# Second matmul of the first two row blocks: product 7 as a one-level product in block 0, sums moved to VectorE, and a new order of fill jobs and operand loads in block 1

A Trainium2 kernel in Tile, reviewed for correctness before it was run.

## The reference

~~~python
import numpy as np
def setup_inputs():
    batch, seq_len, hidden_dim = 8, 1024, 1024
    intermediate_dim = 4 * hidden_dim
    return {
        "x": np.random.randn(batch, seq_len, hidden_dim).astype(np.float32),
        "w1": np.random.randn(hidden_dim, intermediate_dim).astype(np.float32),
        "w2": np.random.randn(intermediate_dim, hidden_dim).astype(np.float32),
    }
def reference(x: np.ndarray, w1: np.ndarray, w2: np.ndarray) -> np.ndarray:
    h = x @ w1
    h = 0.5 * h * (1 + np.tanh(np.sqrt(2 / np.pi) * (h + 0.044715 * h ** 3)))
    return (h @ w2).astype(np.float32)
import numpy as _np_drawn
_drawn = setup_inputs
def setup_inputs():
    _np_drawn.random.seed(129880786)
    return _drawn()
~~~

## The kernel before

This version passed the check below.

Parts that the change does not touch are left out, as marked.

~~~python
from contextlib import ExitStack
import concourse.bass as bass
import concourse.tile as tile
from concourse import bass_utils, mybir
from concourse.masks import make_identity
from concourse._compat import with_exitstack
F32 = mybir.dt.float32
DT = mybir.dt.float16
GT = mybir.dt.float16
GELU = mybir.ActivationFunctionType.Gelu_apprx_tanh
ADD = mybir.AluOpType.add
SUB = mybir.AluOpType.subtract
P = 128
W_TERM = {1: "11", 2: "21", 3: "22"}
W_SUM = {5: ("12", SUB, "11"), 6: ("22", SUB, 5), 7: ("22", SUB, "12"), 4: ("21", SUB, 6)}
S_TERM = {1: "11", 2: "12", 4: "22"}
S_SUM = {7: ("11", SUB, "21"), 6: ("22", SUB, 7), 5: ("21", ADD, "22"), 3: ("12", SUB, 6)}
SUMS = tuple(W_SUM)
BLOCKS = ("11", "21", "12", "22")
STEPS = (1, 2, 6, 5, 7, 3, 4)
GROUPS = ((1, 5), ("s1", "s5"), (2, "s2"), (6, 7), (3, "s3"), (4,))
MADE_HALF = 3
ROOM = (("11", 4), ("11", 8), ("11", 12), ("22", 4), ("22", 8), ("22", 12), ("21", 4), ("21", 8), ("21", 12))
PAIR = """
m11 m36' m15 g111' z32' m21 h40' z11 c1 g221' m51 m37' g210' m55 z33' m25 c5 m12 z34' m16 z51
h41' z12 m56 g211' m17 z52 m32' m13 z13 m33' a0 d' m52 m57 m53 g120' z21 m14 h60 p0 z53 e20 a1
m54 s0 m34' p1 m26 m31 e21 m35 g121' h61 z22 z31 e30 m27 m22 s1 m23 h70 z23 g110 e31 z24 h71 u0
m24 g220 u1
""".split()
X_SUMS = """
0z11:35 0z13:15 0z21:55 0z53:36 0a1:56 0m22:37 1m51:57 1m55:16 1m25:17 1z12:54 1m56:14 1h60:34
""".split()
SPLIT_IN_M1 = (2, 3)
def slots(table):
    return {(int(k[0]), int(k[1])): v.split() for k, v in (row.split(":") for row in table.split(";"))}
DEEP = ((7, 4), (1, 2, 7, 4))
DEEP_STEPS = (1, 5, 6, 2, 7, 3, 4)
FILL = (
    slots("""10:g60 p15;11:g61 p16;12:g62 p17;13:g63
    ;20:g50 w50 w51;21:g51 w52;22:w53 g52;23:g53 p14
    ;50:w60 w61;51:w62 w63;52:g30 g31;53:g32 g33
    ;60:w70 w71;61:w72 w73;62:w40 w41;63:w42 w43
    ;30:p75 s75;31:p76 s77;32:s76 p77;33:s73 p74
    ;70:p45 X5;71:p46 s45;72:s47;73:p47 X7;74:p44;75:s46 X6;76:s43
    ;40:q5;41:q6 X3;42:q7;43:q4""".replace("\n    ", "")),
    slots("""10:s25;11:s27;12:g60;13:s26 g61;14:s23;15:g62;16:g63
    ;20:g50;21:g51;22:g52;23:g53;24:w60;25:w61
    ;50:w62 w63;51:p55 p56;52:g30 g31;53:g32 g33
    ;60:p57 p54;61:p65 p66;62:p67 p64;63:s75
    ;30:s77;31:s76;32:s73
    ;70:x5;71:x7;72:s45;73:x6;74:s47;75:x3;76:s46
    ;40:s43;42:i2;43:i3""".replace("\n    ", "")),
)
FILL_2 = slots("""00:a46 a45
    ;41:a43;42:a17;43:a16;44:a15;45:a13;46:i2
    ;11:g611 g612;12:g621 g622;13:a27;14:a26;15:a25;16:a23
    ;21:g511 g521;22:g512 g522;23:a57;24:a56;25:a55;26:a53
    ;51:g311 g312;52:g321 g322;53:a67;54:a66;55:a65;56:a63
    ;61:n5;63:a77;64:a76;65:a75;66:a73;67:n7
    ;71:y11 y12;72:y21 y22;73:a37;74:a36 w11;75:a35 w12;76:a33 w21;77:w22
    ;31:z11 z12;32:z21 z22;36:n6;37:n3""".replace("\n    ", ""))
@with_exitstack
def kernel_body(
# ... lines 64 to 69 left out
):
# ... lines 71 to 73 left out
    T, H = x2.shape
    _, I = w1.shape
    _, O = w2.shape
    SB = 1024
    HT = SB // 2
    NSB = T // SB
    KH = H // P // 2
    NI = I // P // 2
    OH = O // 2
    NQ = HT // P
    QC = 4
    QW = QC * P
    HALF = QC * OH // 2
    up = ctx.enter_context(tc.tile_pool(name="up", bufs=26))
    gp = ctx.enter_context(tc.tile_pool(name="gp", bufs=1))
    gcp = ctx.enter_context(tc.tile_pool(name="gcp", bufs=4))
    tp = ctx.enter_context(tc.tile_pool(name="tp", bufs=10))
    consts = ctx.enter_context(tc.tile_pool(name="consts", bufs=1))
    dram = ctx.enter_context(tc.tile_pool(name="dram", bufs=1, space=bass.MemoryType.DRAM))
    xdram = ctx.enter_context(tc.tile_pool(name="xdram", bufs=2, space=bass.MemoryType.DRAM))
    pp = ctx.enter_context(tc.tile_pool(name="pp", bufs=8, space=bass.MemoryType.PSUM))
    w1v = w1.rearrange("(k p) (b i) -> b p k i", p=P, b=2)
    w2v = w2.rearrange("(a c p) (b o) -> b a p c o", a=2, p=P, b=2)
    w1_d = {
        (q, ks): dram.tile([P, 2, len(ks), KH * 2 * P], DT, name=f"w1_d{q}_{n}")
        for q in range(NI // QC)
        for n, ks in enumerate(GROUPS + (("12",),))
    }
    in_d = {m: dram.tile([P, 4, NI // 2, OH // 2], DT, name=f"in_d{m}") for m in range(1, 8)}
    w2_d = {
        (k, m): dram.tile([P, 2, 2, HALF], DT, name=f"w2_d{k}_{m}")
# ... lines 105 to 108 left out
    def psum():
        return pp.tile([P, HT], F32, name="ps")
    def temp():
        return tp.tile([P, HT], F32, name="tmp")
    def unit(rows, cols):
        return up.tile([P, rows, cols], DT, name="u")
    def tt(out, in0, in1, op, pin=False):
        i = nc.vector.tensor_tensor(out=out, in0=in0, in1=in1, op=op)
        if pin:
# ... lines 118 to 128 left out
    def flat(t):
        return t.rearrange("p a b -> p (a b)")
    def load_in_order(out, in_, **kw):
        return tc.keep_in_program_order(nc.sync.dma_start(out=out, in_=in_, **kw))
    def act_copy(out, in_):
        tc.keep_in_program_order(nc.scalar.copy(out=out, in_=in_))
    def pool_copy(out, in_):
        pool_last[0] = nc.gpsimd.tensor_copy(out=out, in_=in_)
    pool_last = [None]
    def columns(t, c, n=1):
# ... lines 139 to 141 left out
    def cast_in(dst, src, cast, staged=False, view=lambda st: st):
        if staged:
            st = up.tile([P] + list(src.shape[1:]), F32, name="u")
        else:
            st = gcp.tile([P] + list(src.shape[1:]), F32, name="gc")
        load_in_order(st, src)
        cast(out=dst, in_=view(st))
    class MadeQuad:
        def __init__(self, q, first, store):
# ... lines 151 to 153 left out
            if not first:
                for b in ("12", "11", "22", "21"):
                    nc.sync.dma_start(out=halves(self.raw[b]), in_=w1_at(q, term.get(b, b)))
        def load(self):
            for b, t in self.raw.items():
                k0 = (int(b[0]) - 1) * KH
# ... lines 160 to 167 left out
        def load_cols(self, b, c, n, cast):
            cs = slice(c * P, (c + n) * P)
            kn = 2 * KH // n
            staged = []
            for k in range(0, 2 * KH, kn):
                st = gcp.tile([P, kn, n * P], F32, name="gc")
                load_in_order(st, w1v[b, :, k:k + kn, cs])
                staged.append((k, st, cast[k // KH] if isinstance(cast, tuple) else cast))
            def casts():
                for k, st, cast in staged:
                    for a in range(k // KH, (k + kn) // KH):
                        tc.keep_in_program_order(cast(
                            out=columns(self.raw[f"{a + 1}{b + 1}"], c, n),
                            in_=st[:, a * KH - k:(a + 1) * KH - k, :],
                        ))
            return casts
        def sum(self, m, cols=None, pin=False):
            if m not in self.ops:
                self.ops[m] = self.raw["12"] if m == 7 and not self.first else unit(2 * KH, 2 * P)
            u, op, v = W_SUM[m]
            out, in0, in1 = (
                t if cols is None else columns(t, *cols)
                for t in (self.ops[m], *(self.ops[b] if isinstance(b, int) else self.raw[b] for b in (u, v)))
            )
            tt(out, in0, in1, op, pin)
            if self.store:
                nc.gpsimd.dma_start(out=w1_at(self.q, m), in_=halves(self.ops[m]))
        def inner_sums(self, m, engine=nc.vector):
            t = self.ops[m].rearrange("p (h k c) (e n) -> p h k c e n", h=2, k=2, e=2)
            s = up.tile([P, 2, 4, 2, P], DT, name="u")
            def operand(b):
                if isinstance(b, int):
                    return s[:, :, list(S_SUM).index(b)]
                return t[:, :, int(b[1]) - 1, :, int(b[0]) - 1, :]
            for j, (u, op, v) in S_SUM.items():
                tc.keep_in_program_order(
                    engine.tensor_tensor(out=operand(j), in0=operand(u), in1=operand(v), op=op)
                )
            nc.gpsimd.dma_start(
                out=w1_at(self.q, f"s{m}"),
                in_=s.rearrange("p h j c n -> p h (j c n)"),
            )
        def chunk(self, m, c):
            return columns(self.ops[m], c % QC)
        def keep_raw(self):
            for b, t in self.raw.items():
                load_in_order(w1_at(self.q, term.get(b, b)), halves(t))
    class StoredHalf:
        def __init__(self, i, room=()):
            q, h = divmod(i, 2)
            self.ops, self.sums = {}, {}
            self.room = list(room)
            for ks in GROUPS:
# ... lines 221 to 225 left out
                elif 0 < i < MADE_HALF:
                    two = self.two(ks)
                if two is not None:
                    nc.sync.dma_start(
                        out=two[:, :len(ks)].rearrange("p e n -> p (e n)"),
                        in_=w1_d[q, ks][:, h].rearrange("p e n -> p (e n)"),
                    )
        def two(self, ks):
            two = self.room.pop(0) if self.room else up.tile([P, 2, KH * 2 * P], DT, name="u")
            for e, m in enumerate(ks):
                if isinstance(m, str):
                    self.sums[int(m[1])] = two[:, e].rearrange("p (j c n) -> p j c n", j=4, c=2)
                else:
                    self.ops[m] = two[:, e].rearrange("p (k n) -> p k n", k=KH)
            return two
        def make(self):
            s = self.two(("s1", "s5")).rearrange("p e (j c n) -> p e j c n", j=4, c=2)
            t = self.both.rearrange("p e (k c r n) -> p e k c r n", k=2, c=2, r=2)
            def operand(b):
                if isinstance(b, int):
                    return s[:, :, list(S_SUM).index(b)]
                return t[:, :, int(b[1]) - 1, :, int(b[0]) - 1, :]
            for j, (u, op, v) in S_SUM.items():
                tc.keep_in_program_order(
                    nc.gpsimd.tensor_tensor(out=operand(j), in0=operand(u), in1=operand(v), op=op)
                )
        def chunk(self, m, c):
            return self.ops[m][:, :, c % 2 * P:(c % 2 + 1) * P]
    class XOps(dict):
        def __init__(self, blocks):
            self.blocks = blocks
            self.inner = {}
            for m, b in S_TERM.items():
                self[m] = blocks[b]
        def make(self, m, cols=slice(None), pin=False, engine=None):
            u, op, v = {5: ("21", ADD, "22"), 7: ("11", SUB, "21"), 6: ("22", SUB, 7), 3: ("12", SUB, 6)}[m]
            if m not in self:
                self[m] = self.blocks["21"] if m == 7 else unit(KH, HT)
            in0, in1 = (self[b] if isinstance(b, int) else self.blocks[b] for b in (u, v))
            if engine is not None:
                tc.keep_in_program_order(
                    engine.tensor_tensor(out=self[m], in0=in0, in1=in1, op=op)
                )
                return
            tt(self[m][:, :, cols], in0[:, :, cols], in1[:, :, cols], op, pin)
        def make_inner(self, m):
            self.inner[m] = up.tile([P, 4, 2, HT // 2], DT, name="u")
            for j in W_SUM:
                self.inner_sum(m, j)
        def inner_sum(self, m, j):
            if m not in self.inner:
                self.inner[m] = gcp.tile([P, 4, 2, HT // 2], DT, name="gc")
            def operand(b):
                if isinstance(b, int):
                    return self.inner[m][:, SUMS.index(b)]
                k, t = int(b[0]) - 1, int(b[1]) - 1
                return self[m][:, 2 * k:2 * k + 2, t * HT // 2:(t + 1) * HT // 2]
            u, op, v = W_SUM[j]
            tt(operand(j), operand(u), operand(v), op, True)
    def x_blocks():
        return {b: unit(KH, HT) for b in ("22", "21", "12", "11")}
    def keep_clock(bank, n):
        for _ in range(n):
            tc.keep_in_program_order(
                nc.tensor.matmul(bank, lhsT=idle[:, :P], rhs=idle, start=True, stop=True)
            )
    class First:
        def __init__(self):
            self.identity = consts.tile([P, P], DT, name="identity")
            make_identity(nc, self.identity)
            self.idle = psum()
            keep_clock(self.idle, 7)
            self.xs = XOps(x_blocks())
            self.rows = {}
            for q in range(NQ):
                self.load(0, q)
            self.quad = MadeQuad(0, True, False)
            casts = [self.quad.load_cols(b, 0, 2, nc.vector.tensor_copy) for b in range(2)]
            for q in range(NQ):
                self.load(1, q)
            for q in range(NQ):
                self.cast(0, q)
                self.transpose(0, q)
                keep_clock(self.idle, 2)
            for cast in casts:
                cast()
            self.more = [self.quad.load_cols(b, 2, 2, nc.scalar.copy) for b in range(2)]
        def load(self, a, q):
            r0 = a * HT + q * P
            self.rows[a, q] = up.tile([P, 2, HT], F32, name="u")
            load_in_order(flat(self.rows[a, q]), x2[r0:r0 + P, :])
        def cast(self, a, q):
            xn = tp.tile([P, 2, HT], DT, name="tmp")
            tc.keep_in_program_order(nc.vector.tensor_copy(out=xn, in_=self.rows[a, q]))
            self.rows[a, q] = xn
        def transpose(self, a, q):
            xn = self.rows[a, q]
            for k in (1, 0):
                ps = pp.tile([P, 2 * HT], DT, name="ps")[:, :HT]
                for j in range(KH):
                    tc.keep_in_program_order(nc.tensor.matmul(
                        ps[:, j * P:(j + 1) * P],
                        lhsT=xn[:, k, j * P:(j + 1) * P],
# ... lines 329 to 339 left out
        def pair(self, gelu):
            def plain(bank, a, b, c, part=None):
                cols = slice(None) if part is None else slice(part * HT // 2, (part + 1) * HT // 2)
                for r in (1, 2):
                    w = columns(self.quad.raw[f"{r}{b}"], c)
                    for k in range(KH):
# ... lines 346 to 350 left out
                        ))
            def sums(h):
                for m in ("x5", "w5", "x7", "x6", "w6", "x3"):
                    if m[0] == "x":
# ... lines 355 to 379 left out
    def x_cast(s, after, rows=range(0, SB, P), xb=None):
        if xb is None:
            xb = xdram.tile([SB, H], DT, name="xb")
# ... lines 383 to 385 left out
        return xb
    def x_cast_paced(s, g_chunk, q, xb, pin=False):
        mark = nc.gpsimd.tensor_copy(out=pace, in_=g_chunk[:, :2])
        if pin:
            tc.keep_in_program_order(mark)
        return x_cast(s, mark, range(q * P, (q + 2) * P, P), xb)
    def x_transpose(xb, dma, blocks=None, which=range(4)):
        blocks = blocks or x_blocks()
        for b, t in [list(blocks.items())[i] for i in which]:
# ... lines 395 to 412 left out
    def gelu_into(out, src):
        gelu_last[0] = nc.scalar.activation(out=out, in_=src, func=GELU)
        tc.keep_in_program_order(gelu_last[0])
    def difference(g, j, engine=nc.vector):
        if j >= 0:
            cs = slice(2 * j, 2 * j + 2)
# ... lines 419 to 421 left out
    def g_tile(b):
        return gp.tile([P, NI, HT], GT, name=f"g{b}")
    def g_tiles():
        return {b: g_tile(b) for b in ("11", "12", "21", "22")}
    def room(g, at):
        for b, c in at:
            t = g[b][:, c:c + KH, :].rearrange("p c n -> p (c n)")
            yield t.rearrange("p (e n) -> p e n", e=2)
    def matmul1(xs, sb, quads, start=None, tail=None):
# ... lines 431 to 452 left out
        for j in range(NI // 2):
# ... lines 454 to 497 left out
            half = (len(jobs) + 1) // 2
            if start is not None and j == 1:
                rest = jobs[2:]
                half, jobs = 2, [lambda m=m: quads[0].sum(m, (2, 2), True) for m in (7, 4)] + jobs[:2]
            elif start is not None and j == 2:
                half, jobs = 2, rest
            if sb == 1:
# ... lines 505 to 510 left out
            if end:
# ... lines 512 to 514 left out
                gelu("11", cs[1], a[1])
                if tail is not None:
                    tail(g)
                for h in range(2):
                    five(h)
                for h in range(2):
                    seven(h)
                    gelu("22", cs[h], p5[h])
                    three(h)
                for h in range(2):
                    product(banks_a[h], source, xs, 4, cs[h], False)
                    gelu("21", cs[h], banks_a[h])
                for h in range(2):
                    add(t[h], banks_c[h])
                    gelu("12", cs[h], t[h])
            else:
# ... lines 531 to 540 left out
                    gelu("11", cs[h], a[h])
                three(0)
                three(1)
                seven(0)
                seven(1)
                for h in range(2):
                    gelu("22", cs[h], p5[h])
                for h in range(2):
                    add(t[h], banks_c[h])
                late = (source, cs, banks_a, t)
            for job in jobs[half:]:
                job()
            if sb == 1 and j == 0:
                for m in (2, 3, 1, 5):
                    quads[0].inner_sums(m, nc.gpsimd)
            if sb == 1 and j < 2 * len(SPLIT_IN_M1):
                splits = split_in_m1(SPLIT_IN_M1[j // 2], j % 2)
            if sb == 1 and j > 4:
                for q in {5: (0,), 6: (1,), 7: (2, 3)}[j]:
                    nxt["xb"] = x_cast_paced(sb + 1, g["11"][:, 2 * j + 1, :], 2 * q, nxt.get("xb"))
        difference(g, NI // 2 - 1)
        return g, nxt.get("xb")
    left, right = slice(0, HT // 2), slice(HT // 2, HT)
    class Pair:
        def __init__(self, j, source, xs, g):
            self.j, self.source, self.xs, self.g = j, source, xs, g
            self.whole = (1, 5) if j == 0 else ()
# ... lines 568 to 579 left out
        def part(self, m, i):
            h, cols = {5: (1, right), 2: (0, left), 3: (0, right)}.get(i, (1, left))
            b = {1: "a", 5: "c", 2: "b", 3: "d"}[m]
            first = h == 1 and (b, 1) not in self.banks
            out = self.bank(b, h)[:, cols]
            ops, xs = self.source.ops[m], self.xs
            for k in range(2):
# ... lines 587 to 589 left out
                else:
                    w = self.source.sums[m][:, list(S_SUM).index(i), k, :]
                if i in W_TERM:
                    o, t = (int(d) - 1 for d in W_TERM[i])
                    x = xs[m][:, 2 * o + k, t * HT // 2:(t + 1) * HT // 2]
                else:
                    x = xs.inner[m][:, SUMS.index(i), k, :]
                tc.keep_in_program_order(nc.tensor.matmul(
                    out, lhsT=w, rhs=x, start=first and k == 0, stop=k == 1,
                    skip_group_check=not first,
                ))
        def run(self, key):
            kind, m, i = key[0], int(key[1:2] or 0), int(key[2:3] or 0)
            bank, temp = self.bank, self.temp
# ... lines 604 to 608 left out
            elif kind == "h":
                self.half(m, i, False)
            elif kind in "cz" and m in self.whole:
                pass
            elif kind == "c":
                act_copy(temp("c", m)[:, left], bank("a" if m == 1 else "c", 1)[:, right])
            elif kind == "z" and m in (1, 5):
                b = "a" if m == 1 else "c"
# ... lines 617 to 639 left out
            else:
                b, h = key[1:3], int(key[3])
                src = temp("p", h) if b == "22" else bank({"11": "b", "21": "a", "12": "d"}[b], h)
                gelu_into(self.g[b][:, 2 * self.j + h, :], src)
    def matmul1_late(xs, sb, quads, g):
        n = NI // 2
        nxt = {}
# ... lines 647 to 696 left out
    class Deep:
        def __init__(self, m, t, pieces, sums=None):
            self.m, self.pieces = m, pieces
            self.x, self.s = {b: inner_block(t, b) for b in BLOCKS}, {}
            self.y = {} if sums is None else sums
            self.banks, self.copies = {}, {}
        def make(self, j, pool):
            u, op, v = S_SUM[j]
            if pool is up:
                self.s[j] = up.tile([P, NI // 2, HT // 2], GT, name="u")
            else:
                self.s[j] = gcp.tile([P, NI // 2, HT // 2], GT, name="gc")
            in0, in1 = (self.s[t] if isinstance(t, int) else self.x[t] for t in (u, v))
            tt(self.s[j], in0, in1, op, True)
        def load(self, steps):
            for j in steps:
                self.y[j] = unit(NI // 2, OH // 2)
# ... lines 714 to 719 left out
                else:
                    load_in_order(self.y[j], in_d[self.m][:, SUMS.index(j)])
        def moving(self, j, c):
            if j in self.y:
                return self.y[j][:, c, :]
            k, b = (int(d) - 1 for d in W_TERM[j])
            return chunks(self.pieces()[2 * k + c // QC])[:, b, c % QC, :]
        def bank(self, q):
            if q not in self.banks:
                self.banks[q] = psum()
            return self.banks[q]
        def step(self, j, i):
            h, cols = {5: (1, right), 2: (0, left), 3: (0, right)}.get(j, (1, left))
            bank = self.bank(2 * h + i)
            t = self.x[S_TERM[j]] if j in S_TERM else self.s[j]
            for c in range(NI // 2):
                tc.keep_in_program_order(nc.tensor.matmul(
                    bank[:, cols],
                    lhsT=t[:, c, i * P:(i + 1) * P],
                    rhs=self.moving(j, c),
                    start=(j == 1 and c == 0),
                    stop=(c == NI // 2 - 1),
                    skip_group_check=j != 1,
                ))
            low = self.banks[2 + i]
            if j == 1:
                act_copy(self.bank(i)[:, left], low[:, left])
            elif j == 5:
                if not self.copies:
                    t = temp()
                    self.copies.update({0: t[:, left], 1: t[:, right]})
                act_copy(self.copies[i], low[:, right])
            elif j == 6:
                tt(self.bank(i)[:, right], self.copies[i], low[:, left], ADD, True)
            elif j == 7:
                tt(low[:, right], self.copies[i], low[:, left], ADD, True)
    def matmul2_made(sb, g, keep_w1, xb, early=None):
        raw = {b: [] for b in BLOCKS}
        sums = {}
        def bring(b, cast, staged):
            for q in range(NI // QC):
                t = unit(2, HALF)
                raw[b].append(t)
                if sb:
                    load_in_order(t, w2_at(q, term.get(b, b)))
                    continue
                for j in range(0, QC, 2):
                    c = q * QC + j
                    cast_in(
                        chunks(t)[:, :, j:j + 2, :],
                        w2v[int(b[1]) - 1, int(b[0]) - 1, :, c:c + 2, :],
                        cast,
                        staged,
                        view=lambda st: st.rearrange("p c (o n) -> p o c n", o=2),
                    )
                if q == 0 and keep_w1 is not None and b == "11":
                    keep_w1()
        def keep(b):
            if sb == 0:
                for q in range(NI // QC):
                    load_in_order(w2_at(q, term.get(b, b)), raw[b][q])
        over = {6: "11", 7: "12", 4: "21"}
        def make(m, q, engine=nc.vector):
            if m not in sums:
                sums[m] = raw[over[m]] if m in over else [unit(2, HALF) for _ in range(NI // QC)]
            u, op, v = W_SUM[m]
            in0, in1 = (sums[b][q] if isinstance(b, int) else raw[b][q] for b in (u, v))
            tc.keep_in_program_order(
                engine.tensor_tensor(out=sums[m][q], in0=in0, in1=in1, op=op)
            )
            if sb != (m in DEEP[0]):
                n = 1 if q < 2 else 2
                nc.gpsimd.dma_start(out=w2_at(q, m)[:, :n], in_=sums[m][q][:, :n])
        def pieces(m):
            return raw[W_TERM[m]] if m in W_TERM else sums[m]
        def rows(t, q):
            return t[:, :, q * P:(q + 1) * P]
        operands = {1: "11", 2: "12", 4: "22", 7: "21", 5: "11", 3: "12"}
        splits, made = {}, {}
        for m in (1, *SUMS):
            made[m] = {}
            splits[m] = split_jobs(m, lambda m=m: pieces(m), made[m])
        s2, a, p5, t6, at, v = {}, {}, {}, {}, {}, []
        deep = {}
        for m in DEEP[sb]:
            if m == 1 and early is not None:
                deep[m] = early
                early.pieces = lambda: raw["11"]
            else:
                deep[m] = Deep(m, g[operands[m]], lambda m=m: pieces(m), None if sb else made[m])
        def half_of(q):
            return v[q // 2][:, q % 2, :]
        def run(key):
            for job in FILL[sb].get(key, ()):
                kind, m, n = job[0], int(job[1]), int(job[2:] or 0)
                if kind == "g" and m == 6:
                    s2[n] = gcp.tile([P, NI, P], GT, name="gc")
                    tt(s2[n], rows(g["22"], n), rows(g["21"], n), SUB, True)
                elif kind == "g" and m == 5:
                    tt(rows(g["11"], n), s2[n], rows(g["11"], n), ADD, True)
                elif kind == "g":
                    tt(rows(g["12"], n), rows(g["12"], n), s2[n], SUB, True)
                elif kind == "w":
                    make(m, n)
                elif kind == "p":
                    splits[m][SUMS.index(n)]()
                elif kind == "s":
                    deep[m].make(n, up if m == 2 else gcp)
                elif kind == "x":
                    xs.make(m, pin=True)
                elif kind == "X":
                    xs.make(m, engine=nc.gpsimd)
                elif kind == "q":
                    quad.sum(m, pin=True)
                else:
                    xs.make_inner(m)
        def post(m, q, bank):
            if m in (1, 5, 6):
                t = {1: a, 5: p5, 6: t6}[m]
                t[q] = temp()
                act_copy(t[q], bank)
                if m == 6:
                    if q % 2 == 0:
                        v.append(up.tile([P, 2, OH], F32, name="u"))
                    act_copy(half_of(q), bank)
            elif m == 7:
                t = half_of(q)
                tt(t, t, bank, ADD, True)
                tt(p5[q], p5[q], t, ADD, True)
                store(sb, "22", q, p5[q])
            elif m == 4:
                t = half_of(q)
                tt(t, t, bank, ADD, True)
                store(sb, "21", q, t)
            else:
                t = {2: a, 3: t6}[m][q]
                tt(t, t, bank, ADD, True)
                at[q] = store(sb, {2: "11", 3: "12"}[m], q, t)
        bring("11", pool_copy, False)
        if sb:
            deep[1].load((5, 6))
            bring("12", None, True)
            deep[1].load((7, 4))
            for q in range(NI // QC):
                make(5, q, nc.gpsimd)
            bring("21", None, False)
        else:
            bring("21", pool_copy, False)
            bring("12", act_copy, True)
        keep("11")
        banks = {"a": [], "c": []}
        def events(m, q):
            nonlocal xs, xb, quad
            if (m, q) == (1, 0) and sb:
                deep[2].load((5, 6))
            if (m, q) == (1, 3) and sb:
                deep[2].load((7, 4))
            if (m, q) == (2, 0) and sb:
                bring("22", None, False)
            if (m, q) == (5, 0) and sb == 0:
                xb = x_cast(sb + 1, nc.gpsimd.tensor_copy(out=pace, in_=p5[0][:, :2]))
            if (m, q) == ((5, 0) if sb else (6, NQ - 1)):
                xs = XOps(x_transpose(xb, load_in_order))
                keep("22")
            if (m, q) == (6, 0) and sb:
                deep[7].load(DEEP_STEPS)
            if (m, q) == (7, 0) and sb:
                deep[4].load(DEEP_STEPS)
            if (m, q) == (3, NQ - 1) and sb == 0:
                quad = MadeQuad(0, False, True)
            if (m, q) == (4, 0) and sb:
                quad = StoredHalf(0)
            if (m, q) == (1, NQ - 1) and sb == 0:
                sums[5] = [unit(2, HALF) for _ in range(NI // QC)]
                for t in sums[5]:
                    act_copy(t[:, 0, :1], warm)
                bring("22", act_copy, True)
                keep("21")
                keep("12")
            run((m, q))
        xs = quad = None
        for m, name, first in (
            (1, "a", True), (2, None, True), (5, "c", True), (6, "a", False),
            (3, "c", False), (7, None, True), (4, None, True),
        ):
            if m in deep:
                d = deep[m]
                for n, j in enumerate(DEEP_STEPS):
                    for i in range(2):
                        d.step(j, i)
                        if j in (3, 4):
                            post(m, i if j == 3 else 2 + i, d.banks[i if j == 3 else 2 + i])
                    events(m, n)
                if name is not None:
                    banks[name] = [d.banks[q] for q in range(NQ)]
                continue
            for q in range(NQ):
                if name is None:
                    bank = psum()
                else:
                    if first:
                        banks[name].append(psum())
                    bank = banks[name][q]
                matmuls2(bank, s2[q] if m == 6 else rows(g[operands[m]], q), pieces(m), first)
                post(m, q, bank)
                events(m, q)
        return xs, [quad]
    def split_jobs(m, pieces, t):
        def operand(v, h):
            if isinstance(v, int):
                return t[v][:, h * QC:(h + 1) * QC, :]
            k, b = int(v[0]) - 1, int(v[1]) - 1
            return chunks(pieces()[2 * k + h])[:, b]
        def make(n):
            u, op, v = W_SUM[n]
            t[n] = unit(NI // 2, OH // 2)
            for h in range(2):
                tt(t[n][:, h * QC:(h + 1) * QC, :], operand(u, h), operand(v, h), op, True)
            nc.gpsimd.dma_start(out=in_d[m][:, SUMS.index(n)], in_=t[n])
        return [lambda n=n: make(n) for n in SUMS]
    def split_in_m1(m, h):
        raw, t = [], {}
        for k in range(2):
            raw.append(gcp.tile([P, 2, HALF], DT, name="gc"))
            q = 2 * k + h
            load_in_order(raw[k], w2_at(q, m))
        def make(i, n):
            u, op, v = W_SUM[n]
            if i % 2 == 0:
                t["two"] = gcp.tile([P, 2, HALF], DT, name="gc")
# ... lines 950 to 952 left out
            )
            tt(t[n], in0, in1, op, True)
            nc.gpsimd.dma_start(
                out=in_d[m][:, i, h * QC:(h + 1) * QC, :].rearrange("p c n -> p (c n)"), in_=t[n]
            )
        return [lambda i=i, n=n: make(i, n) for i, n in enumerate(SUMS)]
    def inner_block(t, b):
        a, k = int(b[0]) - 1, int(b[1]) - 1
        return t[:, k * NI // 2:(k + 1) * NI // 2, a * HT // 2:(a + 1) * HT // 2]
    def quarter(acc, b):
        a, o = int(b[0]) - 1, int(b[1]) - 1
        return acc[a][:, :, o * OH // 2:(o + 1) * OH // 2]
    def pair(t):
        return t.rearrange("p (i n) -> p i n", i=2)
    class Inner:
        def __init__(self, m, t, rows=lambda a, t: None, part=lambda b, t: None, base=None):
            self.m, self.rows, self.part, self.base = m, rows, part, base
            self.x, self.s, self.y = {b: inner_block(t, b) for b in BLOCKS}, {}, {}
        def load(self, steps=STEPS):
            for j in steps:
                if j in self.y:
# ... lines 974 to 985 left out
        def make(self, j, engine=nc.vector):
            u, op, v = S_SUM[j]
            self.s[j] = gcp.tile([P, NI // 2, HT // 2], GT, name="gc")
# ... lines 989 to 1040 left out
    def half():
        return up.tile([P, 2, OH], F32, name="u")
    def matmul2(sb, g, early, nxt):
# ... lines 1044 to 1057 left out
        def add(o, m, b):
            t = quarter(into[o], b)
            tt(t, t, quarter(into[m], b), ADD, True)
        def run(key):
            for job in FILL_2.get(key, ()):
                kind, m, b = job[0], int(job[1]), job[-2:]
# ... lines 1064 to 1112 left out
    idle = consts.tile([P, HT], DT, name="idle")
    nc.vector.memset(idle, 0.0)
    warm = consts.tile([P, 1], F32, name="warm")
    pace = consts.tile([P, 2], DT, name="pace")
# ... lines 1117 to 1134 left out
_INS = ['x', 'w1', 'w2']
_OUTS = [((8, 1024, 1024), 'float32')]
def kernel(**inputs):
# ... lines 1138 to 1144 left out
    for name in _INS:
# ... lines 1146 to 1149 left out
        args.append(nc.dram_tensor(f"in_{name}_dram", a.shape, _mybir.dt.from_np(a.dtype), kind="ExternalInput").ap())
    for i, (shape, dtype) in enumerate(_OUTS):
        dt = _mybir.dt.from_np(_np.dtype(dtype))
        args.append(nc.dram_tensor(f"out_{i}_dram", shape, dt, kind="ExternalOutput").ap())
# ... lines 1154 to 1159 left out
~~~

## The change

In the first row block, only product 4 is still computed with the inner Strassen level. Product 7 becomes a plain product accumulated into the banks that already hold products 1 and 6. The sums that ran on GpSimd (x sums, inner w1 sums, w2 sum 5) move to VectorE at chosen points of the fill tables. In the second row block the w2 blocks and the inner operands of products 7 and 4 are loaded earlier, so that the in-order sync queue keeps ahead of TensorE.

~~~diff
--- before.py
+++ after.py
@@ -32,23 +32,25 @@
 """.split()
 SPLIT_IN_M1 = (2, 3)
 def slots(table):
     return {(int(k[0]), int(k[1])): v.split() for k, v in (row.split(":") for row in table.split(";"))}
-DEEP = ((7, 4), (1, 2, 7, 4))
+DEEP = ((4,), (1, 2, 7, 4))
+SPLIT_IN_M2 = (7, 4)
 DEEP_STEPS = (1, 5, 6, 2, 7, 3, 4)
 FILL = (
     slots("""10:g60 p15;11:g61 p16;12:g62 p17;13:g63
     ;20:g50 w50 w51;21:g51 w52;22:w53 g52;23:g53 p14
     ;50:w60 w61;51:w62 w63;52:g30 g31;53:g32 g33
-    ;60:w70 w71;61:w72 w73;62:w40 w41;63:w42 w43
-    ;30:p75 s75;31:p76 s77;32:s76 p77;33:s73 p74
-    ;70:p45 X5;71:p46 s45;72:s47;73:p47 X7;74:p44;75:s46 X6;76:s43
-    ;40:q5;41:q6 X3;42:q7;43:q4""".replace("\n    ", "")),
-    slots("""10:s25;11:s27;12:g60;13:s26 g61;14:s23;15:g62;16:g63
-    ;20:g50;21:g51;22:g52;23:g53;24:w60;25:w61
-    ;50:w62 w63;51:p55 p56;52:g30 g31;53:g32 g33
-    ;60:p57 p54;61:p65 p66;62:p67 p64;63:s75
-    ;30:s77;31:s76;32:s73
+    ;60:w40 w41;61:w42 w43;62:p45 p46;63:p47 p44
+    ;30:w70 w71;31:w72 w73;32:p75 p76;33:p77 s45
+    ;70:p74;71:s47 x5;72:s46;73:s43 x7
+    ;40:x6;41:x3;42:q5;43:q6;44:q7;45:q4;46:i2 i3 i1 i5""".replace("\n    ", "")),
+    slots("""00:w50 w51 w52 w53
+    ;10:s25;11:s27;12:s26 g60;13:s23;14:g61;15:g62;16:g63
+    ;20:g50;21:g51;22:g52;23:g53;24:w60
+    ;50:w61 w62;51:w63 p55;52:g30 g31;53:g32 g33
+    ;60:p56 p57;61:p54 p65;62:p66 p67;63:p64
+    ;30:s75;31:s77;32:s76;33:s73
     ;70:x5;71:x7;72:s45;73:x6;74:s47;75:x3;76:s46
     ;40:s43;42:i2;43:i3""".replace("\n    ", "")),
 )
 FILL_2 = slots("""00:a46 a45
@@ -191,19 +193,17 @@
             )
             tt(out, in0, in1, op, pin)
             if self.store:
                 nc.gpsimd.dma_start(out=w1_at(self.q, m), in_=halves(self.ops[m]))
-        def inner_sums(self, m, engine=nc.vector):
+        def inner_sums(self, m):
             t = self.ops[m].rearrange("p (h k c) (e n) -> p h k c e n", h=2, k=2, e=2)
             s = up.tile([P, 2, 4, 2, P], DT, name="u")
             def operand(b):
                 if isinstance(b, int):
                     return s[:, :, list(S_SUM).index(b)]
                 return t[:, :, int(b[1]) - 1, :, int(b[0]) - 1, :]
             for j, (u, op, v) in S_SUM.items():
-                tc.keep_in_program_order(
-                    engine.tensor_tensor(out=operand(j), in0=operand(u), in1=operand(v), op=op)
-                )
+                tt(operand(j), operand(u), operand(v), op, True)
             nc.gpsimd.dma_start(
                 out=w1_at(self.q, f"s{m}"),
                 in_=s.rearrange("p h j c n -> p h (j c n)"),
             )
@@ -256,18 +256,13 @@
             self.blocks = blocks
             self.inner = {}
             for m, b in S_TERM.items():
                 self[m] = blocks[b]
-        def make(self, m, cols=slice(None), pin=False, engine=None):
+        def make(self, m, cols=slice(None), pin=False):
             u, op, v = {5: ("21", ADD, "22"), 7: ("11", SUB, "21"), 6: ("22", SUB, 7), 3: ("12", SUB, 6)}[m]
             if m not in self:
                 self[m] = self.blocks["21"] if m == 7 else unit(KH, HT)
             in0, in1 = (self[b] if isinstance(b, int) else self.blocks[b] for b in (u, v))
-            if engine is not None:
-                tc.keep_in_program_order(
-                    engine.tensor_tensor(out=self[m], in0=in0, in1=in1, op=op)
-                )
-                return
             tt(self[m][:, :, cols], in0[:, :, cols], in1[:, :, cols], op, pin)
         def make_inner(self, m):
             self.inner[m] = up.tile([P, 4, 2, HT // 2], DT, name="u")
             for j in W_SUM:
@@ -549,11 +544,8 @@
                     add(t[h], banks_c[h])
                 late = (source, cs, banks_a, t)
             for job in jobs[half:]:
                 job()
-            if sb == 1 and j == 0:
-                for m in (2, 3, 1, 5):
-                    quads[0].inner_sums(m, nc.gpsimd)
             if sb == 1 and j < 2 * len(SPLIT_IN_M1):
                 splits = split_in_m1(SPLIT_IN_M1[j // 2], j % 2)
             if sb == 1 and j > 4:
                 for q in {5: (0,), 6: (1,), 7: (2, 3)}[j]:
@@ -778,17 +770,15 @@
             if sb == 0:
                 for q in range(NI // QC):
                     load_in_order(w2_at(q, term.get(b, b)), raw[b][q])
         over = {6: "11", 7: "12", 4: "21"}
-        def make(m, q, engine=nc.vector):
+        def make(m, q):
             if m not in sums:
                 sums[m] = raw[over[m]] if m in over else [unit(2, HALF) for _ in range(NI // QC)]
             u, op, v = W_SUM[m]
             in0, in1 = (sums[b][q] if isinstance(b, int) else raw[b][q] for b in (u, v))
-            tc.keep_in_program_order(
-                engine.tensor_tensor(out=sums[m][q], in0=in0, in1=in1, op=op)
-            )
-            if sb != (m in DEEP[0]):
+            tt(sums[m][q], in0, in1, op, True)
+            if sb != (m in SPLIT_IN_M2):
                 n = 1 if q < 2 else 2
                 nc.gpsimd.dma_start(out=w2_at(q, m)[:, :n], in_=sums[m][q][:, :n])
         def pieces(m):
             return raw[W_TERM[m]] if m in W_TERM else sums[m]
@@ -798,18 +788,20 @@
         splits, made = {}, {}
         for m in (1, *SUMS):
             made[m] = {}
             splits[m] = split_jobs(m, lambda m=m: pieces(m), made[m])
-        s2, a, p5, t6, at, v = {}, {}, {}, {}, {}, []
+        s2, a, p5, t6, at, v = {}, {}, {}, {}, {}, {}
         deep = {}
         for m in DEEP[sb]:
             if m == 1 and early is not None:
                 deep[m] = early
                 early.pieces = lambda: raw["11"]
             else:
                 deep[m] = Deep(m, g[operands[m]], lambda m=m: pieces(m), None if sb else made[m])
         def half_of(q):
-            return v[q // 2][:, q % 2, :]
+            if q % 2 not in v:
+                v[q % 2] = up.tile([P, 2, OH], F32, name="u")
+            return v[q % 2][:, q // 2, :]
         def run(key):
             for job in FILL[sb].get(key, ()):
                 kind, m, n = job[0], int(job[1]), int(job[2:] or 0)
                 if kind == "g" and m == 6:
@@ -826,27 +818,29 @@
                 elif kind == "s":
                     deep[m].make(n, up if m == 2 else gcp)
                 elif kind == "x":
                     xs.make(m, pin=True)
-                elif kind == "X":
-                    xs.make(m, engine=nc.gpsimd)
                 elif kind == "q":
                     quad.sum(m, pin=True)
+                elif sb:
+                    xs.make_inner(m)
                 else:
-                    xs.make_inner(m)
+                    quad.inner_sums(m)
         def post(m, q, bank):
             if m in (1, 5, 6):
                 t = {1: a, 5: p5, 6: t6}[m]
                 t[q] = temp()
                 act_copy(t[q], bank)
-                if m == 6:
-                    if q % 2 == 0:
-                        v.append(up.tile([P, 2, OH], F32, name="u"))
+                if m == 6 and 7 in deep:
                     act_copy(half_of(q), bank)
             elif m == 7:
-                t = half_of(q)
-                tt(t, t, bank, ADD, True)
-                tt(p5[q], p5[q], t, ADD, True)
+                if m in deep:
+                    t = half_of(q)
+                    tt(t, t, bank, ADD, True)
+                    tt(p5[q], p5[q], t, ADD, True)
+                else:
+                    act_copy(half_of(q), bank)
+                    tt(p5[q], p5[q], bank, ADD, True)
                 store(sb, "22", q, p5[q])
             elif m == 4:
                 t = half_of(q)
                 tt(t, t, bank, ADD, True)
@@ -856,36 +850,39 @@
                 tt(t, t, bank, ADD, True)
                 at[q] = store(sb, {2: "11", 3: "12"}[m], q, t)
         bring("11", pool_copy, False)
         if sb:
-            deep[1].load((5, 6))
             bring("12", None, True)
-            deep[1].load((7, 4))
-            for q in range(NI // QC):
-                make(5, q, nc.gpsimd)
+            deep[1].load((5, 6, 7, 4))
             bring("21", None, False)
+            run((0, 0))
         else:
             bring("21", pool_copy, False)
             bring("12", act_copy, True)
         keep("11")
         banks = {"a": [], "c": []}
         def events(m, q):
             nonlocal xs, xb, quad
-            if (m, q) == (1, 0) and sb:
-                deep[2].load((5, 6))
-            if (m, q) == (1, 3) and sb:
-                deep[2].load((7, 4))
-            if (m, q) == (2, 0) and sb:
-                bring("22", None, False)
+            if sb:
+                if (m, q) == (1, 0):
+                    deep[2].load((5, 6))
+                elif (m, q) == (1, 3):
+                    deep[2].load((7, 4))
+                elif (m, q) == (1, 6):
+                    bring("22", None, False)
+                elif (m, q) == (5, 0):
+                    deep[7].load(DEEP_STEPS)
+                    xs = XOps(x_transpose(xb, load_in_order, which=range(2)))
+                    deep[4].load(DEEP_STEPS[:3])
+                    x_transpose(xb, load_in_order, xs.blocks, range(2, 4))
+                elif (m, q) == (7, 0):
+                    deep[4].load(DEEP_STEPS[3:])
             if (m, q) == (5, 0) and sb == 0:
                 xb = x_cast(sb + 1, nc.gpsimd.tensor_copy(out=pace, in_=p5[0][:, :2]))
-            if (m, q) == ((5, 0) if sb else (6, NQ - 1)):
+            if (m, q) == (5, NQ - 1) and sb == 0:
+                keep("22")
+            if (m, q) == (6, NQ - 1) and sb == 0:
                 xs = XOps(x_transpose(xb, load_in_order))
-                keep("22")
-            if (m, q) == (6, 0) and sb:
-                deep[7].load(DEEP_STEPS)
-            if (m, q) == (7, 0) and sb:
-                deep[4].load(DEEP_STEPS)
             if (m, q) == (3, NQ - 1) and sb == 0:
                 quad = MadeQuad(0, False, True)
             if (m, q) == (4, 0) and sb:
                 quad = StoredHalf(0)
@@ -899,9 +896,9 @@
             run((m, q))
         xs = quad = None
         for m, name, first in (
             (1, "a", True), (2, None, True), (5, "c", True), (6, "a", False),
-            (3, "c", False), (7, None, True), (4, None, True),
+            (3, "c", False), (7, None if 7 in deep else "a", 7 in deep), (4, None, True),
         ):
             if m in deep:
                 d = deep[m]
                 for n, j in enumerate(DEEP_STEPS):
~~~

## The check

The check is the build for the chip, then a run in the instruction-level simulator with its race detector on. The run must end, and the outputs must be finite and agree with the reference within bounds. The ways it can end:

A. it passes
B. a data race: two accesses to the same memory (SBUF, PSUM or DRAM) that nothing orders, a PSUM bank conflict among them
C. a semaphore race: a wait that different increments can meet, or an increment or clear that is not ordered with a wait and can change what the wait sees
D. deadlock or hang: instructions wait on each other for ever, whether the build finds the cycle, the simulator stops, or the run times out
E. NaN or inf turns up in an output or on the way
F. wrong values: finite, but they differ from the reference by more than the check allows
G. a read of memory that was never written or still holds another tile's data, or an access out of bounds
H. the build refuses the kernel: no space, an operand or instruction that the hardware rules do not allow, or a check of the builder such as low-precision accumulation
I. the chip stops the program with an error

## The review, before the run

**Algebra of product 7, block 0.** The loop entry is now `(7, "a", False)`. Bank `a` therefore holds m1+m6+m7. `act_copy(half_of(q), bank)` keeps that for output 21, and `tt(p5[q], p5[q], bank, ADD, True)` gives output 22. `t6` was copied after m6, so output 12 is unaffected. Safe.

**PSUM.** Banks `a` (4) and `c` (4) fill the 8 slots. `c` is free after m3, so deep 4 gets four banks. Its seeded banks need their written bits set, as the Trainium skill's PSUM page explains. The one-level products wrote those banks before and used them for accumulation. ACT and DVE now both read an `a` bank after m7. Same-bank accesses within one tensor are serialised by the scheduler. Low risk.

**Stores and tables.** `sb != (m in SPLIT_IN_M2)` still stores sums 7 and 4 in block 0 and sums 5 and 6 in block 1. Every `p` job for m = 1, 7, 4 (block 0) and m = 5, 6 (block 1) is still present, so `in_d` is complete. Every `g`, `w` and `s` job is present. x5 precedes x7, which overwrites block 21. q5 precedes i5. Keys 70 to 73 fit the four events of a plain product, and 40 to 46 fit the seven of a deep one. `run((0, 0))` touches only `raw` and `sums`, and `w2_d` by the stores of sum 5.

**gcp (4 slots).** In block 0, s45 to s43 follow the release of the `s2` tiles. In block 1, g60 to g63 each follow the release of one of the early operands, if those sit in `gcp`. Safe.

**up (26 slots of 4 KiB), block 0.**
- At (6,3): 4 each for sums 6, raw 12, sums 4, raw 22, made 4 and x, which is 24.
- At (3,3), p77 would be the 27th. However, raw 22 is freed by m3's matmuls and p75 by its DMA, both already issued. Safe.

**up, block 1, start.** raw 11, raw 12, y1, raw 21 and sums 5 make 20. raw 12 is freed after w53. At (1,6), raw 11, raw 21, sums 5, y2, the s2x operands and raw 22 make 24. Safe.

**up, block 1, from (5,0): the least trusted place.** After m2 these remain:
- raw 11, becoming sums 6: 4 tiles, needed by m6 and the p6x jobs.
- sums 5: 4 tiles, needed by m5 and p55 to p54.
- raw 22: 4 tiles, needed by m3.

That is 12. The event then issues `deep[7].load(DEEP_STEPS)` (7 units), two x blocks, `deep[4].load(DEEP_STEPS[:3])` (3 units) and two more x blocks. That is 14, for a total of exactly 26.

Event (5,1) runs `w63 p55`. w63 is in place, but p55 executes `t[n] = unit(NI // 2, OH // 2)`, a 27th tile. What could release a slot first?
- sums 5 is read by p55 itself and by p56, p57 and p54, all later on VectorE.
- sums 6 is read by p65 to p64, also later on VectorE.
- raw 22 waits for m3, whose `g["12"]` operand needs g30 to g33 at 52 and 53, behind p55.
- y7 and y4 wait for products 7 and 4, which come after m3 on TensorE. The x blocks wait for later sums and the next first matmul.

All these VectorE jobs are pinned (`tt(..., op, True)`), so none can pass p55. Nothing frees a slot. ACT would also block in `half_of(0)` after m6, which needs another tile of the same tag.

The old order fitted. At (5,0) it brought only 4 x blocks (16), then p55 and p56 (18). The seven y7 units came at (6,0), where p55 was already releasable, with a peak of 26. Moving 10 more units ahead of p55 removes that room.

**Chances:** A 7, B 2, C 1, D 84, E 1, F 2, G 1, H 2, I 0.

Forecast: D

## The result

The version deadlocked.

~~~text
DeadlockException: Deadlock detected!
Tile u_3423 (needed by I-3424, InstTensorTensor from kernel.py::118) is waiting for a slot of tag 'u' (without tag= or offset=, a tile's tag is its name) of pool 'up' (bufs=26); all of that tag's slots are held by u_2991, u_2993, u_2995, u_2997, u_3023, u_3024, u_3025, u_3026, u_3190, u_3192, u_3194, u_3196, u_3358, u_3360, u_3362, u_3364, u_3366, u_3368, u_3370, u_3372, u_3373, u_3374, u_3375, u_3384, u_3386, u_3388.
If the tiles on a line above must be live at the same time, raise bufs= for their tag or give some of them another tag.
  line 1151, in kernel: with _tile.TileContext(nc) as tc:
~~~

## The repair

A later version passed the same check. Against the failing version:

~~~diff
--- before.py
+++ after.py
@@ -39,22 +39,22 @@
 FILL = (
     slots("""10:g60 p15;11:g61 p16;12:g62 p17;13:g63
     ;20:g50 w50 w51;21:g51 w52;22:w53 g52;23:g53 p14
     ;50:w60 w61;51:w62 w63;52:g30 g31;53:g32 g33
     ;60:w40 w41;61:w42 w43;62:p45 p46;63:p47 p44
     ;30:w70 w71;31:w72 w73;32:p75 p76;33:p77 s45
     ;70:p74;71:s47 x5;72:s46;73:s43 x7
     ;40:x6;41:x3;42:q5;43:q6;44:q7;45:q4;46:i2 i3 i1 i5""".replace("\n    ", "")),
     slots("""00:w50 w51 w52 w53
-    ;10:s25;11:s27;12:s26 g60;13:s23;14:g61;15:g62;16:g63
-    ;20:g50;21:g51;22:g52;23:g53;24:w60
-    ;50:w61 w62;51:w63 p55;52:g30 g31;53:g32 g33
-    ;60:p56 p57;61:p54 p65;62:p66 p67;63:p64
+    ;11:s25;12:s27;14:s26;15:s23
+    ;21:g60;22:g61 g50;23:g51;24:g62;25:g63 g52;26:g53
+    ;50:w60 w61;51:w62 w63;52:g30 g31;53:g32 g33
+    ;60:p55 p56;61:p57 p54;62:p65 p66;63:p67 p64
     ;30:s75;31:s77;32:s76;33:s73
     ;70:x5;71:x7;72:s45;73:x6;74:s47;75:x3;76:s46
     ;40:s43;42:i2;43:i3""".replace("\n    ", "")),
 )
 FILL_2 = slots("""00:a46 a45
     ;41:a43;42:a17;43:a16;44:a15;45:a13;46:i2
     ;11:g611 g612;12:g621 g622;13:a27;14:a26;15:a25;16:a23
     ;21:g511 g521;22:g512 g522;23:a57;24:a56;25:a55;26:a53
     ;51:g311 g312;52:g321 g322;53:a67;54:a66;55:a65;56:a63
@@ -207,34 +207,34 @@
                 out=w1_at(self.q, f"s{m}"),
                 in_=s.rearrange("p h j c n -> p h (j c n)"),
             )
         def chunk(self, m, c):
             return columns(self.ops[m], c % QC)
         def keep_raw(self):
             for b, t in self.raw.items():
                 load_in_order(w1_at(self.q, term.get(b, b)), halves(t))
     class StoredHalf:
-        def __init__(self, i, room=()):
+        def __init__(self, i, room=(), dma=nc.sync.dma_start):
             q, h = divmod(i, 2)
             self.ops, self.sums = {}, {}
             self.room = list(room)
             for ks in GROUPS:
                 two = None
                 if ks != ("s1", "s5"):
                     two = self.two(ks)
                     if ks == (1, 5):
                         self.both = two
                 elif 0 < i < MADE_HALF:
                     two = self.two(ks)
                 if two is not None:
-                    nc.sync.dma_start(
-                        out=two[:, :len(ks)].rearrange("p e n -> p (e n)"),
-                        in_=w1_d[q, ks][:, h].rearrange("p e n -> p (e n)"),
+                    dma(
+                        two[:, :len(ks)].rearrange("p e n -> p (e n)"),
+                        w1_d[q, ks][:, h].rearrange("p e n -> p (e n)"),
                     )
         def two(self, ks):
             two = self.room.pop(0) if self.room else up.tile([P, 2, KH * 2 * P], DT, name="u")
             for e, m in enumerate(ks):
                 if isinstance(m, str):
                     self.sums[int(m[1])] = two[:, e].rearrange("p (j c n) -> p j c n", j=4, c=2)
                 else:
                     self.ops[m] = two[:, e].rearrange("p (k n) -> p k n", k=KH)
             return two
@@ -686,24 +686,21 @@
         o0 = (int(o[1]) - 1) * OH
         rows = out2[r0:r0 + HT // 2, o0:o0 + OH].rearrange("(i p) n -> p i n", p=P)
         return nc.gpsimd.dma_start(out=rows, in_=src, **kw)
     class Deep:
         def __init__(self, m, t, pieces, sums=None):
             self.m, self.pieces = m, pieces
             self.x, self.s = {b: inner_block(t, b) for b in BLOCKS}, {}
             self.y = {} if sums is None else sums
             self.banks, self.copies = {}, {}
-        def make(self, j, pool):
+        def make(self, j):
             u, op, v = S_SUM[j]
-            if pool is up:
-                self.s[j] = up.tile([P, NI // 2, HT // 2], GT, name="u")
-            else:
-                self.s[j] = gcp.tile([P, NI // 2, HT // 2], GT, name="gc")
+            self.s[j] = gcp.tile([P, NI // 2, HT // 2], GT, name="gc")
             in0, in1 = (self.s[t] if isinstance(t, int) else self.x[t] for t in (u, v))
             tt(self.s[j], in0, in1, op, True)
         def load(self, steps):
             for j in steps:
                 self.y[j] = unit(NI // 2, OH // 2)
                 if j in W_TERM:
                     k, b = (int(d) - 1 for d in W_TERM[j])
                     load_in_order(
                         self.y[j].rearrange("p c n -> p (c n)"),
@@ -771,30 +768,34 @@
                 for q in range(NI // QC):
                     load_in_order(w2_at(q, term.get(b, b)), raw[b][q])
         over = {6: "11", 7: "12", 4: "21"}
         def make(m, q):
             if m not in sums:
                 sums[m] = raw[over[m]] if m in over else [unit(2, HALF) for _ in range(NI // QC)]
             u, op, v = W_SUM[m]
             in0, in1 = (sums[b][q] if isinstance(b, int) else raw[b][q] for b in (u, v))
             tt(sums[m][q], in0, in1, op, True)
-            if sb != (m in SPLIT_IN_M2):
+            if sb == 0 and m in SPLIT_IN_M2:
                 n = 1 if q < 2 else 2
                 nc.gpsimd.dma_start(out=w2_at(q, m)[:, :n], in_=sums[m][q][:, :n])
+        def keep_sum(m):
+            for q in range(NI // QC):
+                n = 1 if q < 2 else 2
+                load_in_order(w2_at(q, m)[:, :n], sums[m][q][:, :n])
         def pieces(m):
             return raw[W_TERM[m]] if m in W_TERM else sums[m]
         def rows(t, q):
             return t[:, :, q * P:(q + 1) * P]
         operands = {1: "11", 2: "12", 4: "22", 7: "21", 5: "11", 3: "12"}
         splits, made = {}, {}
         for m in (1, *SUMS):
             made[m] = {}
-            splits[m] = split_jobs(m, lambda m=m: pieces(m), made[m])
+            splits[m] = split_jobs(m, lambda m=m: pieces(m), made[m], sb and m == 6)
         s2, a, p5, t6, at, v = {}, {}, {}, {}, {}, {}
         deep = {}
         for m in DEEP[sb]:
             if m == 1 and early is not None:
                 deep[m] = early
                 early.pieces = lambda: raw["11"]
             else:
                 deep[m] = Deep(m, g[operands[m]], lambda m=m: pieces(m), None if sb else made[m])
         def half_of(q):
@@ -810,19 +811,19 @@
                 elif kind == "g" and m == 5:
                     tt(rows(g["11"], n), s2[n], rows(g["11"], n), ADD, True)
                 elif kind == "g":
                     tt(rows(g["12"], n), rows(g["12"], n), s2[n], SUB, True)
                 elif kind == "w":
                     make(m, n)
                 elif kind == "p":
                     splits[m][SUMS.index(n)]()
                 elif kind == "s":
-                    deep[m].make(n, up if m == 2 else gcp)
+                    deep[m].make(n)
                 elif kind == "x":
                     xs.make(m, pin=True)
                 elif kind == "q":
                     quad.sum(m, pin=True)
                 elif sb:
                     xs.make_inner(m)
                 else:
                     quad.inner_sums(m)
         def post(m, q, bank):
@@ -849,49 +850,45 @@
                 t = {2: a, 3: t6}[m][q]
                 tt(t, t, bank, ADD, True)
                 at[q] = store(sb, {2: "11", 3: "12"}[m], q, t)
         bring("11", pool_copy, False)
         if sb:
             bring("12", None, True)
             deep[1].load((5, 6, 7, 4))
             bring("21", None, False)
             run((0, 0))
+            keep_sum(5)
+            deep[2].load((5, 6, 7, 4))
+            bring("22", None, False)
         else:
             bring("21", pool_copy, False)
             bring("12", act_copy, True)
         keep("11")
         banks = {"a": [], "c": []}
         def events(m, q):
             nonlocal xs, xb, quad
             if sb:
-                if (m, q) == (1, 0):
-                    deep[2].load((5, 6))
-                elif (m, q) == (1, 3):
-                    deep[2].load((7, 4))
-                elif (m, q) == (1, 6):
-                    bring("22", None, False)
-                elif (m, q) == (5, 0):
+                if (m, q) == (5, NQ - 1):
+                    keep_sum(6)
                     deep[7].load(DEEP_STEPS)
-                    xs = XOps(x_transpose(xb, load_in_order, which=range(2)))
-                    deep[4].load(DEEP_STEPS[:3])
-                    x_transpose(xb, load_in_order, xs.blocks, range(2, 4))
-                elif (m, q) == (7, 0):
-                    deep[4].load(DEEP_STEPS[3:])
+                    xs = XOps(x_transpose(xb, load_in_order))
+                elif (m, q) == (3, 0):
+                    deep[4].load(DEEP_STEPS)
             if (m, q) == (5, 0) and sb == 0:
                 xb = x_cast(sb + 1, nc.gpsimd.tensor_copy(out=pace, in_=p5[0][:, :2]))
             if (m, q) == (5, NQ - 1) and sb == 0:
                 keep("22")
             if (m, q) == (6, NQ - 1) and sb == 0:
                 xs = XOps(x_transpose(xb, load_in_order))
             if (m, q) == (3, NQ - 1) and sb == 0:
                 quad = MadeQuad(0, False, True)
             if (m, q) == (4, 0) and sb:
-                quad = StoredHalf(0)
+                quad = StoredHalf(0, dma=load_in_order)
             if (m, q) == (1, NQ - 1) and sb == 0:
                 sums[5] = [unit(2, HALF) for _ in range(NI // QC)]
                 for t in sums[5]:
                     act_copy(t[:, 0, :1], warm)
                 bring("22", act_copy, True)
                 keep("21")
                 keep("12")
             run((m, q))
         xs = quad = None
@@ -915,30 +912,33 @@
                     bank = psum()
                 else:
                     if first:
                         banks[name].append(psum())
                     bank = banks[name][q]
                 matmuls2(bank, s2[q] if m == 6 else rows(g[operands[m]], q), pieces(m), first)
                 post(m, q, bank)
                 events(m, q)
         return xs, [quad]
-    def split_jobs(m, pieces, t):
+    def split_jobs(m, pieces, t, gate):
         def operand(v, h):
             if isinstance(v, int):
                 return t[v][:, h * QC:(h + 1) * QC, :]
             k, b = int(v[0]) - 1, int(v[1]) - 1
             return chunks(pieces()[2 * k + h])[:, b]
         def make(n):
             u, op, v = W_SUM[n]
             t[n] = unit(NI // 2, OH // 2)
             for h in range(2):
                 tt(t[n][:, h * QC:(h + 1) * QC, :], operand(u, h), operand(v, h), op, True)
-            nc.gpsimd.dma_start(out=in_d[m][:, SUMS.index(n)], in_=t[n])
+            if gate:
+                load_in_order(in_d[m][:, SUMS.index(n)], t[n])
+            else:
+                nc.gpsimd.dma_start(out=in_d[m][:, SUMS.index(n)], in_=t[n])
         return [lambda n=n: make(n) for n in SUMS]
     def split_in_m1(m, h):
         raw, t = [], {}
         for k in range(2):
             raw.append(gcp.tile([P, 2, HALF], DT, name="gc"))
             q = 2 * k + h
             load_in_order(raw[k], w2_at(q, m))
         def make(i, n):
             u, op, v = W_SUM[n]
@@ -1116,19 +1116,19 @@
     first = First()
     xs, quads = first.xs, [first.quad]
     g_late = None
     for sb in range(NSB):
         if sb < 2:
             early = []
             def tail(g):
                 early.append(Deep(1, g["11"], None))
                 for n in (5, 7, 6, 3):
-                    early[0].make(n, gcp)
+                    early[0].make(n)
             g, nxt = matmul1(xs, sb, quads, first if sb == 0 else None, tail if sb else None)
             xs, quads = matmul2_made(sb, g, None if sb else quads[-1].keep_raw, nxt, *early)
             continue
         g, early, nxt = matmul1_late(xs, sb, quads, g_late or g_tiles())
         g_late, quads = matmul2(sb, g, early, nxt)
         xs = nxt
 _INS = ['x', 'w1', 'w2']
 _OUTS = [((8, 1024, 1024), 'float32')]
 def kernel(**inputs):
~~~

## Which parts matter

Each of these was run through the same check:

- only the part of the repair at lines 48 to 216 (from `;10:s25;11:s27;12:s26 g60;13:s23;14:g61;15:g62;16:g63`) of the failing version: passed the check

## Why

**The fault.** In block 1 the event at `(5, 0)` now brings fourteen tiles of tag `u`, one event before `;50:w61 w62;51:w63 p55;52:g30 g31;53:g32 g33` asks for one more. The pool has 26 slots.

**The holders, in code order.** Their numbers match the allocations.
- `u_2991` to `u_2997` are raw 11, now sums 6. Counting two numbers per tile and load through raw 12, the four `deep[1]` units and raw 21 leads to 3023.
- `u_3023` to `u_3026` are sums 5, made as one list in `run((0, 0))`.
- `u_3190` to `u_3196` are raw 22, brought at `(1, 6)`.
- `u_3358` to `u_3370` are the seven units of `deep[7].load(DEEP_STEPS)`.
- `u_3372` to `u_3375` are the four x blocks.
- `u_3384`, `u_3386` and `u_3388` come from `deep[4].load(DEEP_STEPS[:3])`.

That is 12 + 7 + 4 + 3 = 26.

**The waiter.** It comes later in the code than all of these.
- The load of `u_3388` is 3389. The second pair of transposed blocks takes 3390 to 3397, if it uses eight numbers like the first pair.
- w61 and w62 with their stores take 3398 to 3401. The PSUM tile is 3402, sixteen matmuls reach 3418, and the temp and its copy are 3419 and 3420.
- w63 and its store take 3421 and 3422. The `unit` of p55 is then `u_3423`, and its first sum is I-3424, an `InstTensorTensor`. The body of `matmuls2` is left out; sixteen follows from `NI` = 16.

**The cycle.** p55 is pinned on VectorE and waits for a slot.
- Raw 22 is released after product 3. Product 3 reads `g["12"]`, which g30 to g33 rewrite, and these are pinned behind p55.
- Sums 5 still has p55 itself, p56, p57 and p54 as readers. Sums 6 has p65 to p64.
- The y units serve products 7 and 4, which follow product 3. The x blocks have still later readers.

No holder can be released before p55 runs.

**The repair.** The part at lines 48 to 216 passed alone. It holds the block 1 fill table and the `dma` parameter of `StoredHalf`. With `StoredHalf(0)` still the call, the default `nc.sync.dma_start` changes nothing, so the table decides.

The table puts all of w60 to w63 at 50 and 51, keeps g30 to g33 at 52 and 53, and moves p55 to `60:p55 p56`. Slots are still short at `(6, 0)`, where the ACT copy into `half_of(0)` and p55 both need one. TensorE, however, already has the operands of products 6 and 3. Product 3 ends and frees the four slots of raw 22, enough for the two `half_of` tiles, p55 and p56. p57 can follow once p56 has read p55's tile and its store is done, and p54 can take p57's slot. This is a cure: the cycle itself is broken.

**What the cure does not need.** The other lines are absent from that passing run: the moved loads of `deep[2]`, `deep[7]`, `deep[4]`, x and raw 22, and also `keep_sum`, `gate`, the single `gcp` pool in `Deep.make`, and `dma=load_in_order`. Putting the loads later would also lower the count before p55, but that alone was not run. Rows 50 to 63 without the new rows 11 to 26 were not run either, so the evidence does not separate them.

## On a chip

The build stops with the exception, so no program reaches a chip. The waits are real ones among slots, VectorE order and TensorE order. Emitted as they stand, they would be the unsatisfiable dependencies that the Trainium skill's page "Debugging Trainium Hangs" names as a cause of hangs (not run).

## The review in hindsight

The review was right in letter and in place. The deciding step was the count at `(5, 0)`: raw 11 as sums 6, sums 5 and raw 22 make 12, and 7 + 2 + 3 + 2 more make "a total of exactly 26", so p55 asks for "a 27th tile". The tool lists those same 26 tiles, and its number for the waiter fits p55.

The count alone would not have settled it, since a full pool may do no more than delay. The review then asked of each group what could release it, and placed each release behind p55 in pinned VectorE order or behind product 3 on TensorE. The link through raw 22 and g30 to g33 is the one the passing part breaks.

The review laid the fault on the ten units moved ahead of p55. That is sound, but the passing part left those loads where they were and moved p55 instead. By the count the same cycle could be cut at either end; only the second cut was run alone.

## What to carry to other kernels

When loads into a slot pool are moved earlier, count the live tiles at the next instruction that needs a new slot of that tag, and for each holder name its last reader on every engine and DMA queue that touches it, and where each stands in its order. A full pool lets the waiter go on if all the remaining readers of some holder can still run; the next tile of the tag then needs the same check. It is a deadlock if every holder has a reader that is pinned behind the waiter or depends on work that is, also by way of another engine. Moving the waiting job behind the work that lets a holder go can be enough, as the run of the fill table part showed, without more slots.
